# A change to a kernel

A Trainium2 kernel in Tile. Each change is traced through the code before it is run; then its result is given, and at the end why.

## The inputs

From the reference program:

~~~python
D_MODEL = 2048
BATCH = 1
SEQ = 512
DEPTH = 1
MIX_WIDTH = D_MODEL
DIFF_WIDTH = MIX_WIDTH // 2
MLA_WIDTH = MIX_WIDTH - DIFF_WIDTH
DH_DIFF = 64
DV_DIFF = 2 * DH_DIFF
H_DIFF = DIFF_WIDTH // DV_DIFF
QK_NOPE = 128
QK_ROPE = 64
QK_HEAD = QK_NOPE + QK_ROPE
V_MLA = 128
H_MLA = MLA_WIDTH // V_MLA
Q_LORA = 512
KV_LORA = 256
ROPE_THETA = 10000.0
D_FF = ((8 * D_MODEL + 3 * 256 - 1) // (3 * 256)) * 256
REL_BUCKETS = 32
REL_MAX_DIST = 128
Q_BLOCK = 128
EPS = 1e-6
Q_DIFF_COLS = H_DIFF * 2 * DH_DIFF
K_DIFF_COLS = H_DIFF * 2 * DH_DIFF
V_DIFF_COLS = H_DIFF * DV_DIFF
IN_COLS = Q_DIFF_COLS + K_DIFF_COLS + V_DIFF_COLS + Q_LORA + KV_LORA + QK_ROPE
kernel_name = "hybrid_diffattn_mla_adaln_encoder"
_drawn_inputs = setup_inputs
def setup_inputs(seed: int = 0) -> dict:
    key = jax.random.key(seed)
    ks = jax.random.split(key, 24)
    f32 = jnp.float32
    L = DEPTH
    def w(k, shape, fan_in, scale=1.0):
        return jax.random.normal(k, shape, f32) * (scale * fan_in ** -0.5)
    def gain(k, shape):
        return 1.0 + 0.02 * jax.random.normal(k, shape, f32)
    return {
        "x": jax.random.normal(ks[0], (BATCH, SEQ, D_MODEL), f32),
        "c": jax.random.normal(ks[1], (BATCH, D_MODEL), f32),
        "rel_bias": 0.5 * jax.random.normal(ks[2], (REL_BUCKETS, H_DIFF), f32),
        "w_ada": w(ks[3], (L, D_MODEL, 6 * D_MODEL), D_MODEL, 0.5),
        "b_ada": 0.1 * jax.random.normal(ks[4], (L, 6 * D_MODEL), f32),
        "g_norm1": gain(ks[5], (L, D_MODEL)),
        "w_in": w(ks[6], (L, D_MODEL, IN_COLS), D_MODEL),
        "g_q_diff": gain(ks[7], (L, DH_DIFF)),
        "g_k_diff": gain(ks[8], (L, DH_DIFF)),
        "lambda_vecs": 0.1 * jax.random.normal(ks[9], (L, 4, DH_DIFF), f32),
        "g_subln": gain(ks[10], (L, DV_DIFF)),
        "g_q_a": gain(ks[11], (L, Q_LORA)),
        "w_q_b": w(ks[12], (L, Q_LORA, H_MLA * QK_HEAD), Q_LORA),
        "g_kv_a": gain(ks[13], (L, KV_LORA)),
        "w_kv_b": w(ks[14], (L, KV_LORA, H_MLA * (QK_NOPE + V_MLA)), KV_LORA),
        "g_q_mla": gain(ks[15], (L, QK_HEAD)),
        "g_k_mla": gain(ks[16], (L, QK_HEAD)),
        "w_out": w(ks[17], (L, MIX_WIDTH, D_MODEL), MIX_WIDTH),
        "g_norm2": gain(ks[18], (L, D_MODEL)),
        "w_gate": w(ks[19], (L, D_MODEL, D_FF), D_MODEL),
        "w_up": w(ks[20], (L, D_MODEL, D_FF), D_MODEL),
        "w_down": w(ks[21], (L, D_FF, D_MODEL), D_FF),
    }
def setup_inputs(seed=0):
    import zlib
    import numpy as np
    out = dict(_drawn_inputs(seed))
    spreads = {}
    factors = {'rel_bias': 3.503,
     'g_norm1': 8.0,
     'g_q_diff': 8.0,
     'g_k_diff': 8.0,
     'lambda_vecs': 8.0,
     'g_subln': 24.239,
     'g_q_a': 8.0,
     'w_q_b': 3.462,
     'g_kv_a': 8.0,
     'g_q_mla': 8.0,
     'g_k_mla': 8.0,
     'g_norm2': 8.0}
    for name, (base, spread) in spreads.items():
        noise = np.random.default_rng([zlib.crc32(name.encode()), seed]).standard_normal(out[name].shape)
        drawn = base * np.exp(spread * noise) if base else spread * noise
        out[name] = __import__('jax').numpy.asarray(drawn.astype(out[name].dtype))
    for name, factor in factors.items():
        out[name] = (out[name] * factor).astype(out[name].dtype)
    return out
~~~

## The kernel

This version passes the check below.

~~~python
import math
from contextlib import ExitStack
import numpy as np
import concourse.bass as bass
import concourse.tile as tile
from concourse import mybir
from concourse._compat import with_exitstack
F32 = mybir.dt.float32
F32R = mybir.dt.float32r
AF = mybir.ActivationFunctionType
ALU = mybir.AluOpType
AX = mybir.AxisListType
PSUM = bass.MemoryType.PSUM
DRAM = bass.MemoryType.DRAM
P = 128
D = 2048
S = 512
NT = S // P
KC = D // P
H = 8
DFF = 5632
QL = 512
KVL = 256
ROPE = 64
NOPE = 128
QKH = 192
EPS = 1e-6
LAMBDA_INIT = 0.8 - 0.6 * math.exp(-0.3 * 0)
ORDERED = {mybir.EngineType.PE}
N_SLOTS = 45
FIRST = 4
BLOCKS = ((0, 2), (2, 2), (4, 4), (8, 4), (12, 4))
PARTS = (4, 4, 4, 4, 3, 3)
class Weights:
    def __init__(self, nc, pool, plan):
        self.nc, self.pool, self.plan = nc, pool, plan
        self.raw, self.parts, self.at = {}, {}, 0
        self.flip = 0
    def load(self, i):
        if i >= len(self.plan) or i in self.raw or i in self.parts:
            return
        _, shape, srcs, _ = self.plan[i]
        n = int(np.prod(shape))
        raw = self.pool.tile([P, 1024], F32, tag="raw", bufs=3, name="raw")
        if len(srcs.shape) == 3:
            self.nc.sync.dma_start(out=raw[:, :n].rearrange("p (k n) -> p k n", k=shape[0]), in_=srcs)
        else:
            rv = raw[:, :n].rearrange("p (k s n) -> p k s n", k=shape[0], s=3)
            for k in range(shape[0]):
                self.nc.sync.dma_start(out=rv[:, k], in_=srcs[:, k])
        self.raw[i] = raw
    def split(self, i):
        if i >= len(self.plan) or i in self.parts:
            return
        self.load(i)
        nc = self.nc
        _, shape, _, eng = self.plan[i]
        n = int(np.prod(shape))
        raw = self.raw.pop(i)
        hi = self.pool.tile([P, 1024], F32R, tag="hi", bufs=2, name="hi")
        lo = self.pool.tile([P, 1024], F32R, tag="lo", bufs=2, name="lo")
        nc.scalar.copy(out=hi[:, :n], in_=raw[:, :n])
        if eng == "alt":
            self.flip ^= 1
            eng = "dve" if self.flip else "pool"
        e = nc.vector if eng == "dve" else nc.gpsimd
        e.tensor_tensor(out=lo[:, :n], in0=raw[:, :n], in1=hi[:, :n].bitcast(F32), op=ALU.subtract)
        self.parts[i] = tuple(w[:, :n].rearrange("p (k n) -> p k n", k=shape[0]) for w in (hi, lo))
    def get(self, key):
        i = self.at
        assert self.plan[i][0] == key, (self.plan[i][0], key)
        self.at += 1
        self.split(i)
        self.load(i + 1)
        self.split(i + 1)
        self.load(i + 2)
        return self.parts.pop(i)
class Filler:
    def __init__(self, gen):
        self.gen, self.debt, self.done = gen, 0.0, False
    def run(self, us):
        self.debt += us
        while self.debt > 0 and not self.done:
            t = next(self.gen, None)
            if t is None:
                self.done = True
            elif t == 0:
                self.debt = 0
            else:
                self.debt -= t
    def until(self, cond):
        while not cond() and not self.done:
            if next(self.gen, None) is None:
                self.done = True
    def finish(self):
        self.until(lambda: False)
def weight_plan(a):
    w_in = a["w_in"][0]
    qkv = w_in[:, 0:3 * H * P].rearrange("(k p) (s n) -> p k s n", p=P, s=3)
    plan = []
    def rows(w, r0, nk, c0, n):
        return w[r0:r0 + nk * P, c0:c0 + n].rearrange("(k p) n -> p k n", p=P)
    def add_in(h, j):
        plan.append((("in", h, j), [2, 384], qkv[:, 2 * j:2 * j + 2, :, h * P:(h + 1) * P], "pool"))
    for k0, nk in BLOCKS:
        for h in range(FIRST):
            for j in range(k0 // 2, (k0 + nk) // 2):
                add_in(h, j)
    for h in range(FIRST, H):
        for j in range(KC // 2):
            add_in(h, j)
    c0 = 3 * H * P
    for i in range(2):
        for j in range(KC // 4):
            plan.append((("cq", i, j), [4, 256], rows(w_in, j * 512, 4, c0 + i * 256, 256), "pool"))
    for j in range(KC // 2):
        plan.append((("ckv", j), [2, 320], rows(w_in, j * 256, 2, c0 + QL, 320), "pool"))
    def add_out(b, j0, j1):
        for j in range(j0, j1):
            plan.append((("out", b, j), [2, 512], rows(a["w_out"][0], j * 256, 2, b * 512, 512), "alt"))
    for pr in range(4):
        for j in range(2):
            plan.append((("qb", pr, j), [2, 384], rows(a["w_q_b"][0], j * 256, 2, pr * 384, 384), "pool"))
        plan.append((("kvb", pr), [2, 512], rows(a["w_kv_b"][0], 0, 2, pr * 512, 512), "pool"))
        if pr == 1:
            add_out(2, 0, 4)
        elif pr == 3:
            add_out(3, 0, 4)
    add_out(0, 0, 8)
    add_out(1, 0, 8)
    add_out(2, 4, 8)
    add_out(3, 4, 8)
    def pair(j):
        for k4 in range(4):
            for n in ("gate", "up"):
                plan.append(((n, j, k4), [4, 256], rows(a["w_" + n][0], k4 * 512, 4, j * 256, 256), "alt"))
    j = 0
    pair(0)
    for i, n in enumerate(PARTS):
        for q in range(1, n):
            pair(j + q)
        if i + 1 < len(PARTS):
            pair(j + n)
        for b in range(4):
            for q in range(n):
                plan.append((("down", b, j + q), [2, 512], rows(a["w_down"][0], (j + q) * 256, 2, b * 512, 512),
                             "alt"))
        j += n
    return plan
@with_exitstack
def hybrid_layer(ctx, tc, a, out):
    nc = tc.nc
    act, dve, pool, pe, sp = nc.scalar, nc.vector, nc.gpsimd, nc.tensor, nc.sync
    w_ada = a["w_ada"][0].rearrange("(p q) n -> p q n", q=KC)
    b_ada = a["b_ada"]
    x = a["x"][0]
    const = ctx.enter_context(tc.tile_pool(name="const", bufs=1))
    big = ctx.enter_context(tc.tile_pool(name="big", bufs=1))
    wp = ctx.enter_context(tc.tile_pool(name="wp", bufs=1))
    psum = ctx.enter_context(tc.tile_pool(name="psum", bufs=4, space=PSUM))
    dram = ctx.enter_context(tc.tile_pool(name="dram", bufs=1, space=DRAM))
    W = Weights(nc, wp, weight_plan(a))
    def open_pool(name):
        p = tc.tile_pool(name=name, bufs=1, reuse_waits="tile")
        return p, p.__enter__()
    def close_pool(p):
        p[0].__exit__(None, None, None)
    def slot(name, dt=F32R):
        return big.tile([P, S], dt, tag="A", bufs=N_SLOTS, name=name)
    def bank(tag, name):
        return psum.tile([P, 512], F32, tag=tag, name=name)
    turn, spare = [0], ["tmp"]
    def next_tag():
        turn[0] ^= 1
        return "tmp" if turn[0] else "acc"
    def f(ap):
        return ap.bitcast(F32)
    def tsl(t):
        return slice(t * P, (t + 1) * P)
    def mm3(o, ah, al, bh, bl, start, stop):
        pe.matmul(o, ah, bh, start=start, stop=False)
        pe.matmul(o, al, bh, start=False, stop=False)
        pe.matmul(o, ah, bl, start=False, stop=stop)
    ident = const.tile([P, P], F32, name="ident")
    sp.dma_start(out=ident, in_=a["ident"])
    c_col = const.tile([P, KC], F32, name="c_col")
    sp.dma_start(out=c_col, in_=a["c"][0].rearrange("(p q) -> p q", q=KC))
    act.activation(c_col, c_col, AF.Silu)
    ones = const.tile([P, 1], F32, name="ones")
    dve.memset(ones, 1.0)
    ones_r = const.tile([P, P], F32R, name="ones_r")
    act.activation(ones_r, ident, AF.Identity, scale=0.0, bias=ones)
    mhalf = const.tile([P, 4 * NT], F32, name="mhalf")
    dve.memset(mhalf, -0.5)
    def rsqrt(dst, src, scale, eps=EPS):
        n = src.shape[-1]
        pool.tensor_scalar(out=dst, in0=src, scalar1=scale, scalar2=eps, op0=ALU.mult, op1=ALU.add)
        pool.tensor_tensor(out=dst, in0=dst, in1=mhalf[:, :n], op=ALU.pow)
    sh = open_pool("sh")
    st = open_pool("st")
    stage = st[1].tile([P, P], F32, name="stage")
    (C_G1, C_BSH1, C_BSC1, C_G2, C_BSH2, C_BSC2, C_SUB, C_GQ, C_GK, C_QM, C_KM, C_QA, C_KVA, N_SMALL) = (
        0, 16, 32, 48, 64, 80, 96, 97, 98, 99, 100, 101, 105, 107)
    small = const.tile([P, N_SMALL], F32, name="small")
    def rows(r, src, n):
        sp.dma_start(out=stage[r:r + n, :], in_=src.rearrange("(r n) -> r n", n=P))
    N_FIRST = 48
    rows(C_G1, a["g_norm1"][0], 16)
    rows(C_BSH1, b_ada[0, 0:2 * D], 32)
    def scol(c, n=1):
        return small[:, c:c + n]
    anti = const.tile([P, P], F32, name="anti")
    G1 = const.tile([P, KC], F32, name="G1")
    SH1 = const.tile([P, KC], F32, name="SH1")
    G2 = const.tile([P, KC], F32, name="G2")
    SH2 = const.tile([P, KC], F32, name="SH2")
    nlam = const.tile([P, 1], F32, name="nlam")
    vecd = dram.tile([H, 1024], F32, name="vecd")
    rowd = dram.tile([1, D], F32, name="rowd")
    def ada_sum(raws, accs, col0, width, nq, bias=None):
        acc = accs()
        if bias is not None:
            pool.memset(acc[:, :width], 0.0)
            sp.dma_start(out=acc[0:1, :width], in_=bias)
        for j in range(KC // nq):
            raw = raws()
            raw = raw[:, :nq * width].rearrange("p (q n) -> p q n", q=nq)
            sp.dma_start(out=raw, in_=w_ada[:, nq * j:nq * (j + 1), col0:col0 + width])
            for i in range(nq):
                q = nq * j + i
                if bias is None and q == 0:
                    dve.tensor_scalar(out=acc[:, :width], in0=raw[:, i, :width], scalar1=c_col[:, 0:1], scalar2=None,
                                      op0=ALU.mult)
                else:
                    dve.scalar_tensor_tensor(out=acc[:, :width], in0=raw[:, i, :width], scalar=c_col[:, q:q + 1],
                                             in1=acc[:, :width], op0=ALU.mult, op1=ALU.add)
            yield None
        yield acc
    def ada_scale_shift(raws, accs, p_scale, p_shift, k0, nk, G, SH, cg, cbs, cbh, wait, nq=None):
        ks = slice(k0, k0 + nk)
        sums = []
        for part in (p_scale, p_shift):
            acc = None
            for acc in ada_sum(raws, accs, part * D + k0 * P, nk * P, nq or 8 // nk):
                if acc is None:
                    yield None
            sums.append(acc)
        for _ in range(wait):
            yield None
        ps = bank(spare[0], "ps_ada")
        for i, acc in enumerate(sums):
            for m in range(nk):
                pe.matmul(ps[:, i * nk + m:i * nk + m + 1], acc[:, tsl(m)], ones, start=True, stop=True)
        dve.tensor_tensor(out=G[:, ks], in0=ps[:, 0:nk], in1=scol(cbs + k0, nk), op=ALU.add)
        dve.tensor_tensor(out=G[:, ks], in0=G[:, ks], in1=scol(cg + k0, nk), op=ALU.mult)
        dve.tensor_tensor(out=SH[:, ks], in0=ps[:, nk:2 * nk], in1=scol(cbh + k0, nk), op=ALU.add)
        yield None
    def ada_row(raws, accs, part, c0, width, nq, tag, emit):
        acc = None
        col0 = part * D + c0
        for acc in ada_sum(raws, accs, col0, width, nq, b_ada[0:1, col0:col0 + width]):
            if acc is None:
                yield None
        ah, al = accs(F32R), accs(F32R)
        act.copy(out=ah[:, :width], in_=acc[:, :width])
        dve.tensor_tensor(out=al[:, :width], in0=acc[:, :width], in1=f(ah)[:, :width], op=ALU.subtract)
        yield None
        ps = bank(tag or spare[0], "ps_row")
        pe.matmul(ps[:, :width], ones_r, ah[:, :width], start=True, stop=False)
        pe.matmul(ps[:, :width], ones_r, al[:, :width], start=False, stop=True)
        emit(ps[:, :width], c0, width)
        yield None
    def raws0():
        return st[1].tile([P, 1024], F32, tag="araw", bufs=5, name="araw")
    def accs0(dt=F32):
        return st[1].tile([P, 512], dt, tag="acc", bufs=4, name="adaacc")
    ssq1 = st[1].tile([P, NT, 4], F32, name="ssq1")
    rstd1 = st[1].tile([P, NT], F32, name="rstd1")
    xs = [[slot("xs", F32) for _ in range(4)] for _ in range(NT)]
    for t in range(NT):
        for b in range(4):
            sp.dma_start(out=xs[t][b], in_=x[t * P:(t + 1) * P, b * 512:(b + 1) * 512])
    ps = bank("tmp", "ps_small")
    pe.transpose(ps[:, :N_FIRST], stage[:N_FIRST, :], ident[:N_FIRST, :N_FIRST])
    dve.tensor_copy(out=small[:, :N_FIRST], in_=ps[:, :N_FIRST])
    dve.tensor_scalar(out=scol(C_BSC1, 16), in0=scol(C_BSC1, 16), scalar1=1.0, scalar2=None, op0=ALU.add)
    stage2 = st[1].tile([P, P], F32, name="stage2")
    def load_small():
        def rows(r, src, n):
            act.dma_start(out=stage2[r - N_FIRST:r - N_FIRST + n, :], in_=src.rearrange("(r n) -> r n", n=P))
        act.dma_start(out=anti, in_=a["anti"])
        rows(C_G2, a["g_norm2"][0], 16)
        rows(C_BSH2, b_ada[0, 3 * D:5 * D], 32)
        rows(C_SUB, a["g_subln"][0], 1)
        for r, g in ((C_GQ, "g_q_diff"), (C_GK, "g_k_diff")):
            act.dma_start(out=stage2[r - N_FIRST:r - N_FIRST + 1, :].rearrange("r (a b) -> r a b", a=2),
                         in_=a[g][0:1, :].unsqueeze(1).broadcast_to([1, 2, 64]))
        rows(C_QM, a["g_q_mla"][0, 0:NOPE], 1)
        rows(C_KM, a["g_k_mla"][0, 0:NOPE], 1)
        rows(C_QA, a["g_q_a"][0], 4)
        rows(C_KVA, a["g_kv_a"][0], 2)
    def use_small():
        n = N_SMALL - N_FIRST
        ps = bank(spare[0], "ps_small")
        pe.transpose(ps[:, :n], stage2[:n, :], ident[:n, :n])
        dve.tensor_copy(out=small[:, N_FIRST:], in_=ps[:, :n])
        for c, n, s1, op in ((C_BSC2, 16, 1.0, ALU.add), (C_SUB, 1, 1.0 - LAMBDA_INIT, ALU.mult),
                             (C_GQ, 1, 0.125, ALU.mult), (C_QM, 1, QKH ** -0.5, ALU.mult)):
            dve.tensor_scalar(out=scol(c, n), in0=scol(c, n), scalar1=s1, scalar2=None, op0=op)
    for t in range(NT):
        for b in range(4):
            sq = st[1].tile([P, 512], F32, tag="sq", bufs=2, name="sq1")
            act.activation(sq, xs[t][b], AF.Square, accum_out=ssq1[:, t, b:b + 1])
        dve.tensor_reduce(out=rstd1[:, t:t + 1], in_=ssq1[:, t, :], axis=AX.X, op=ALU.add)
        rsqrt(rstd1[:, t:t + 1], rstd1[:, t:t + 1], 1.0 / D)
        for b in range(4):
            dve.tensor_scalar(out=xs[t][b], in0=xs[t][b], scalar1=rstd1[:, t:t + 1], scalar2=None, op0=ALU.mult)
    xnT = []
    for kc in range(KC):
        ps = bank("tmp", "ps_x")
        for t in range(NT):
            pe.transpose(ps[:, tsl(t)], xs[t][kc // 4][:, tsl(kc % 4)], ident)
        xt = slot("xnT", F32)
        act.copy(out=xt, in_=ps)
        xnT.append(xt)
    hT = [None] * KC
    def modulation(k0, nk):
        yield from ada_scale_shift(raws0, accs0, 1, 0, k0, nk, G1, SH1, C_G1, C_BSC1, C_BSH1, 2)
        for kc in range(k0, k0 + nk):
            hh, hl = slot("hh"), slot("hl")
            xt = xnT[kc]
            dve.tensor_scalar(out=xt, in0=xt, scalar1=G1[:, kc:kc + 1], scalar2=SH1[:, kc:kc + 1],
                              op0=ALU.mult, op1=ALU.add)
            act.copy(out=hh, in_=xt)
            pool.tensor_tensor(out=hl, in0=xt, in1=f(hh), op=ALU.subtract)
            hT[kc] = (hh, hl)
            yield None
    def raw_tile(name="raw_in"):
        return sh[1].tile([P, 384], F32, tag="rin", bufs=16, name=name)
    def project(pss, lhs, width, chunks, k0=0, n=None, first=True, last=True, fine=False):
        n = len(lhs) if n is None else n
        kc = k0
        for key in chunks:
            wh, wl = W.get(key)
            nk = wh.shape[1]
            def mm(t, i):
                hh, hl = lhs[kc + i]
                mm3(pss[t][:, :width], hh[:, tsl(t)], hl[:, tsl(t)], wh[:, i], wl[:, i],
                    first and kc + i == k0, last and kc + i == k0 + n - 1)
            if kc + nk < k0 + n:
                for i in range(nk):
                    for t in range(NT):
                        mm(t, i)
                        if fine:
                            yield 3 * width * 0.000424
                    if not fine:
                        yield 12 * width * 0.000424
            else:
                for t in range(NT):
                    for i in range(nk):
                        mm(t, i)
                    if t % 2 or fine:
                        yield (1 if fine else 2) * 3 * nk * width * 0.000424
            kc += nk
    raw_in = {}
    def head_block(h, k0, nk, tag):
        pss = [bank(tag, "ps_in") for _ in range(NT)]
        yield from project(pss, hT, 384, [("in", h, j) for j in range(k0 // 2, (k0 + nk) // 2)], k0, nk)
        if k0 == 0:
            raw_in[h] = [raw_tile() for _ in range(NT)]
        for t in range(NT):
            if k0 == 0:
                act.copy(out=raw_in[h][t], in_=pss[t][:, :384])
            elif t % 2 and k0 + nk < KC:
                tm = st[1].tile([P, 512], F32, tag="sq", bufs=2, name="tm")[:, :384]
                act.copy(out=tm, in_=pss[t][:, :384])
                pool.tensor_tensor(out=raw_in[h][t], in0=raw_in[h][t], in1=tm, op=ALU.add)
            else:
                dve.tensor_tensor(out=raw_in[h][t], in0=raw_in[h][t], in1=pss[t][:, :384], op=ALU.add)
    def block(key, chunks, width):
        pss = [bank("acc", "ps_in") for _ in range(NT)]
        yield from project(pss, hT, width, chunks)
        while len(raw_in) >= FIRST:
            yield 0
        r = [raw_tile() for _ in range(NT)]
        for t in range(NT):
            act.copy(out=r[t][:, :width], in_=pss[t][:, :width])
        raw_in[key] = r
    for _ in modulation(*BLOCKS[0]):
        pass
    for i, (k0, nk) in enumerate(BLOCKS):
        final = i + 1 == len(BLOCKS)
        side = iter(()) if final else modulation(*BLOCKS[i + 1])
        steps = (16 + 4 + (0 if final else BLOCKS[i + 1][1])) / (FIRST * nk * 0.85)
        due = 0.0
        for h in range(1 if final else FIRST):
            tag = next_tag()
            spare[0] = "tmp" if tag == "acc" else "acc"
            for _ in head_block(h, k0, nk, tag):
                due += steps
                while due >= 1:
                    next(side, None)
                    due -= 1
        for _ in side:
            pass
        if i == 1:
            load_small()
        if i == 2:
            use_small()
    close_pool(st)
    wk = open_pool("wk")
    def t2(name):
        return wk[1].tile([P, S], F32R, tag="T2", bufs=n_t2, name=name)
    def p2(name):
        return wk[1].tile([P, S], F32, tag="P", bufs=n_p, name=name)
    def sm(n, tag, bufs=4):
        return const.tile([P, n], F32, tag=tag, bufs=bufs, name=tag)
    def at2(name):
        return wk[1].tile([P, S], F32R, tag=name, bufs=2, name=name)
    def dup_tile(name):
        return sh[1].tile([P, 2, 2, 64], F32, tag="dup", bufs=8, name=name)
    def split_v(src, own=False):
        vv = (wk if own else sh)[1].tile([P, 2, P], F32R, tag="v", bufs=2 if own else 8, name="v")
        act.copy(out=vv[:, 0, :], in_=src)
        dve.tensor_tensor(out=vv[:, 1, :], in0=src, in1=f(vv)[:, 0, :], op=ALU.subtract)
        return vv
    def split_t(ps, hi, lo, gain=None, r=slice(0, P)):
        if gain is None:
            act.copy(out=hi, in_=ps)
            dve.tensor_tensor(out=lo, in0=ps[r], in1=f(hi)[r], op=ALU.subtract)
        else:
            act.activation(hi, ps, AF.Copy, scale=small[:, gain:gain + 1])
            dve.scalar_tensor_tensor(out=lo, in0=ps[r], scalar=small[r, gain:gain + 1], in1=f(hi)[r],
                                     op0=ALU.mult, op1=ALU.subtract)
        return hi, lo
    def stacked(srcs, kind, new, gain=None, perm=None):
        ps = bank("tmp", "ps_" + kind)
        for t in range(NT):
            pe.transpose(ps[:, tsl(t)], srcs[t].rearrange("p a b -> p (a b)"), ident if perm is None else perm)
        hi = new(kind + "2")
        if kind == "q":
            return split_t(ps, hi, hi[64:128, :], gain, slice(64, 128))
        return split_t(ps, hi, new("kl")[0:64, :], gain, slice(0, 64))
    n_t2, n_p, n_sq = 6, 6, 384
    lv = slot("lv", F32)[:, :256].rearrange("p (a b) -> p a b", a=4)
    sp.dma_start(out=lv, in_=a["lambda_vecs"].broadcast_to([P, 4, 64]))
    le = sm(2, "le", 1)
    lp = slot("lp", F32)[:, :128].rearrange("p (a b) -> p a b", a=2)
    dve.tensor_tensor(out=lp, in0=lv[:, 0:4:2, :], in1=lv[:, 1:4:2, :], op=ALU.mult)
    dve.tensor_reduce(out=le, in_=lp, axis=AX.X, op=ALU.add)
    act.activation(le, le, AF.Exp)
    dve.tensor_tensor(out=nlam, in0=le[:, 1:2], in1=le[:, 0:1], op=ALU.subtract)
    dve.tensor_scalar(out=nlam, in0=nlam, scalar1=-LAMBDA_INIT, scalar2=None, op0=ALU.add)
    rb = slot("rb", F32)[0:32, :H]
    sp.dma_start(out=rb, in_=a["rel_bias"])
    for i in range(2):
        oh = slot("oh", F32)
        sp.dma_start(out=oh[0:32, :], in_=a["onehot"][:, i * 512:(i + 1) * 512])
        ps = bank("tmp", "ps_vec")
        pe.matmul(ps[0:H, :], rb, oh[0:32, :], start=True, stop=True)
        vec = slot("vec", F32)
        dve.tensor_copy(out=vec[0:H, :], in_=ps[0:H, :])
        sp.dma_start(out=vecd[:, i * 512:(i + 1) * 512], in_=vec[0:H, :])
    cs = slot("cs", F32)[:, :256].rearrange("p (t s n) -> p t s n", t=NT, s=2)
    sp.dma_start(out=cs, in_=a["rope"].rearrange("(t p) (s n) -> p t s n", p=P, s=2))
    tabs = []
    for i, g in enumerate(("g_q_mla", "g_k_mla")):
        gr = slot("gr", F32)[:, :64].rearrange("p (s n) -> p s n", s=2)
        sp.dma_start(out=gr, in_=a[g][0:1, NOPE:].rearrange("o (s n) -> o s n", s=2).broadcast_to([P, 2, 32]))
        if i == 0:
            pool.tensor_scalar(out=gr, in0=gr, scalar1=QKH ** -0.5, scalar2=None, op0=ALU.mult)
        tc_, ts_ = [sh[1].tile([P, NT, 2, 32], F32, tag="tab", bufs=4, name="tab") for _ in range(2)]
        for h2 in range(2):
            pool.tensor_tensor(out=tc_[:, :, h2, :], in0=cs[:, :, 0, :],
                               in1=gr[:, h2, :].unsqueeze(1).broadcast_to([P, NT, 32]), op=ALU.mult)
            pool.tensor_tensor(out=ts_[:, :, h2, :], in0=cs[:, :, 1, :],
                               in1=gr[:, 1 - h2, :].unsqueeze(1).broadcast_to([P, NT, 32]), op=ALU.mult)
        pool.tensor_scalar(out=ts_[:, :, 0, :], in0=ts_[:, :, 0, :], scalar1=-1.0, scalar2=None, op0=ALU.mult)
        tabs.append((tc_, ts_))
    mixT = [None] * KC
    def diff_norm(h):
        raw = raw_in.pop(h)
        ssq = sm(NT * 4, "ssq", 2)
        rs = sm(NT * 4, "rs", 2)
        for t in range(NT):
            sq = wk[1].tile([P, n_sq], F32, tag="sq", bufs=2, name="sq")[:, :256]
            act.activation(sq, raw[t][:, 0:256], AF.Square)
            dve.tensor_reduce(out=ssq[:, 4 * t:4 * t + 4], in_=sq.rearrange("p (a b) -> p a b", a=4), axis=AX.X,
                              op=ALU.add)
        rsqrt(rs, ssq, 1.0 / 64)
        qd, kd, v = [], [], []
        for t in range(NT):
            for which, dst in ((0, qd), (1, kd)):
                d = dup_tile("qd")
                src = raw[t][:, which * P:(which + 1) * P].rearrange("p (a b) -> p a b", a=2)
                r = rs[:, 4 * t + 2 * which:4 * t + 2 * which + 2]
                pool.tensor_tensor(out=d, in0=src.unsqueeze(2).broadcast_to([P, 2, 2, 64]),
                                   in1=r.unsqueeze(2).unsqueeze(3).broadcast_to([P, 2, 2, 64]), op=ALU.mult)
                dst.append(d)
            v.append(split_v(raw[t][:, 256:384]))
        return qd, kd, v
    strips = {}
    def load_strip(h):
        strip = wk[1].tile([P, 896], F32, tag="strip", bufs=1, name="strip")
        sp.dma_start(out=strip, in_=bass.AP(vecd.tensor, vecd.offset + h * 1024, [[1, P], [1, 896]]))
        return strip
    def diff_attention(h, qd, kd, v, after):
        strip = load_strip(h) if h == 0 else strips.pop(h)
        Q, K = [], []
        for c in range(2):
            Q.append(stacked([q[:, c] for q in qd], "q", t2, C_GQ, anti)[0])
            K.append(stacked([k[:, c] for k in kd], "k", t2, C_GK))
            yield
        st4, zT = {}, []
        def scores(qt):
            Pm = []
            stt = sm(4, "st")
            for c in range(2):
                ps = bank("tmp", "ps_s")
                pe.matmul(ps, Q[c][:, tsl(qt)], K[c][0], start=True, stop=False)
                pe.matmul(ps, Q[c][0:64, tsl(qt)], K[c][1], start=False, stop=True)
                pm = p2("pm")
                o = 384 - 128 * qt
                dve.tensor_tensor_reduce(out=pm, in0=ps, in1=strip[:, o:o + 512], scale=-1.0, scalar=3.0e38,
                                         op0=ALU.add, op1=ALU.min, accum_out=stt[:, c:c + 1])
                act.activation(pm, pm, AF.Exp, scale=-1.0, bias=stt[:, c:c + 1], accum_out=stt[:, 2 + c:3 + c])
                Pm.append(pm)
            cf = sm(2, "cf")
            dve.reciprocal(out=cf[:, 0:1], in_=stt[:, 3:4])
            dve.scalar_tensor_tensor(out=cf[:, 0:1], in0=cf[:, 0:1], scalar=stt[:, 2:3], in1=nlam,
                                     op0=ALU.mult, op1=ALU.mult)
            dve.scalar_tensor_tensor(out=cf[:, 1:2], in0=stt[:, 2:3], scalar=EPS, in1=stt[:, 2:3],
                                     op0=ALU.mult, op1=ALU.mult)
            dve.scalar_tensor_tensor(out=Pm[0], in0=Pm[1], scalar=cf[:, 0:1], in1=Pm[0],
                                     op0=ALU.mult, op1=ALU.add)
            st4[qt] = [Pm[0], cf]
        def trans(qt):
            ps = bank("tmp", "ps_aT")
            for kt in range(NT):
                pe.transpose(ps[:, tsl(kt)], st4[qt][0][:, tsl(kt)], ident)
            st4[qt] += split_t(ps, at2("aTh"), at2("aTl"))
        def values(qt):
            _, cf, ah, al = st4.pop(qt)
            pz = bank("tmp", "ps_z")
            for kt in range(NT):
                pe.matmul(pz[:, 0:256], ah[:, tsl(kt)], v[kt].rearrange("p a b -> p (a b)"), start=(kt == 0),
                          stop=False)
            for kt in range(NT):
                pe.matmul(pz[:, 0:128], al[:, tsl(kt)], v[kt][:, 0, :], start=False, stop=(kt == NT - 1))
            zb = wk[1].tile([P, P], F32, tag="zb", bufs=1, name="zb")
            act.copy(out=zb, in_=pz[:, 128:256])
            z = wk[1].tile([P, P], F32, tag="z", bufs=4, name="z")
            dve.tensor_tensor(out=z, in0=pz[:, 0:128], in1=zb, op=ALU.add)
            zs = sm(2, "zs")
            act.activation(zb, z, AF.Square, accum_out=zs[:, 0:1])
            pool.tensor_scalar(out=zs[:, 0:1], in0=zs[:, 0:1], scalar1=1.0 / P, scalar2=None, op0=ALU.mult)
            pool.tensor_tensor(out=zs[:, 0:1], in0=zs[:, 0:1], in1=cf[:, 1:2], op=ALU.add)
            pool.tensor_tensor(out=zs[:, 1:2], in0=zs[:, 0:1], in1=mhalf[:, 0:1], op=ALU.pow)
            pool.tensor_tensor(out=z, in0=z, in1=zs[:, 1:2].broadcast_to([P, P]), op=ALU.mult)
            zT.append(z)
        yield
        scores(0)
        yield
        scores(1)
        yield
        after()
        for qt in range(NT):
            trans(qt)
            if qt + 2 < NT:
                scores(qt + 2)
                if qt + 3 == NT and h + 1 < H:
                    strips[h + 1] = load_strip(h + 1)
            yield
            values(qt)
        yield
        yield
        def last():
            ps = bank("tmp", "ps_zT")
            for qt in range(NT):
                pe.transpose(ps[:, tsl(qt)], zT[qt], anti)
            mixT[h] = split_t(ps, slot("mh"), slot("ml"), C_SUB)
        tails.append(last)
    tails = []
    epsq = const.tile([P, NT], F32, name="epsq")
    sskpe = const.tile([P, NT], F32, name="sskpe")
    kpe = sh[1].tile([P, NT, 64], F32, name="kpe")
    latT = {}
    def rope(dst, src, tb, t, nh):
        tmp = sh[1].tile([P, 2, 2, 32], F32, tag="rt", bufs=1, name="rt")
        s4 = src.rearrange("p h (s n) -> p h s n", s=2)
        o4 = dst.rearrange("p h (s n) -> p h s n", s=2)
        for i in range(2):
            pool.tensor_tensor(out=tmp[:, :nh, i, :], in0=s4[:, :, 1 - i, :],
                               in1=tb[1][:, t, i, :].unsqueeze(1).broadcast_to([P, nh, 32]), op=ALU.mult)
        pool.tensor_tensor(out=o4, in0=s4, in1=tb[0][:, t].unsqueeze(1).broadcast_to([P, nh, 2, 32]), op=ALU.mult)
        pool.tensor_tensor(out=o4, in0=o4, in1=tmp[:, :nh], op=ALU.add)
    def latents():
        cqa, cqb, ckv = raw_in.pop("cq0"), raw_in.pop("cq1"), raw_in.pop("ckv")
        def ssq(src, dst):
            sq = wk[1].tile([P, n_sq], F32, tag="sq", bufs=2, name="sq")[:, :256]
            act.activation(sq[:, :src.shape[-1]], src, AF.Square, accum_out=dst)
        def columns(name, src, gains):
            for k in range(2):
                ps = bank("acc", "ps_l")
                for t in range(NT):
                    pe.transpose(ps[:, tsl(t)], src[t][:, tsl(k)], ident)
                latT[name].append(split_t(ps, slot(name + "h"), slot(name + "l"), gains + k))
                yield 0.44
        rkv = sm(NT, "rkv", 1)
        part = sm(NT, "cqpart", 1)
        for t in range(NT):
            ssq(ckv[t][:, :KVL], rkv[:, t:t + 1])
        rsqrt(rkv, rkv, 1.0 / KVL)
        for t in range(NT):
            pool.tensor_tensor(out=ckv[t][:, :KVL], in0=ckv[t][:, :KVL], in1=rkv[:, t:t + 1].broadcast_to([P, KVL]),
                               op=ALU.mult)
        latT["cq"], latT["ckv"] = [], []
        yield from columns("cq", cqa, C_QA)
        yield from columns("cq", cqb, C_QA + 2)
        yield from columns("ckv", ckv, C_KVA)
        for t in range(NT):
            ssq(cqa[t][:, :256], epsq[:, t:t + 1])
            ssq(cqb[t][:, :256], part[:, t:t + 1])
            ssq(ckv[t][:, KVL:KVL + ROPE], sskpe[:, t:t + 1])
            rope(kpe[:, t:t + 1, :], ckv[t][:, KVL:KVL + ROPE].unsqueeze(1), tabs[1], t, 1)
        pool.tensor_tensor(out=epsq, in0=epsq, in1=part, op=ALU.add)
        pool.tensor_scalar(out=epsq, in0=epsq, scalar1=EPS / QL, scalar2=EPS * EPS, op0=ALU.mult, op1=ALU.add)
    pairs = {}
    def mla_project(pr):
        pss = [bank("acc", "ps_in") for _ in range(NT)]
        yield from project(pss, latT["cq"], 384, [("qb", pr, 0), ("qb", pr, 1)], fine=True)
        qn, qp = [], []
        rs = sm(2 * NT, "rsq", 3)
        for t in range(NT):
            q = raw_tile("qm")
            dve.tensor_copy(out=q, in_=pss[t][:, :384])
            q = q.rearrange("p (h n) -> p h n", h=2)
            qn.append(q)
            d = dup_tile("qpe")
            rope(d[:, :, 0, :], q[:, :, NOPE:], tabs[0], t, 2)
            pool.tensor_copy(out=d[:, :, 1, :], in_=d[:, :, 0, :])
            qp.append(d)
        for t in range(NT):
            sq = wk[1].tile([P, n_sq], F32, tag="sq", bufs=2, name="sqm").rearrange("p (a b) -> p a b", a=2)
            act.activation(sq, qn[t], AF.Square)
            dve.tensor_reduce(out=rs[:, 2 * t:2 * t + 2], in_=sq, axis=AX.X, op=ALU.add)
        rs2 = rs.rearrange("p (t h) -> p t h", t=NT)
        pool.tensor_scalar(out=rs, in0=rs, scalar1=1.0 / QKH, scalar2=None, op0=ALU.mult)
        pool.tensor_tensor(out=rs2, in0=rs2, in1=epsq.unsqueeze(2).broadcast_to([P, NT, 2]), op=ALU.add)
        pool.tensor_tensor(out=rs, in0=rs, in1=mhalf[:, :2 * NT], op=ALU.pow)
        pss = [bank("acc", "ps_in") for _ in range(NT)]
        yield from project(pss, latT["ckv"], 512, [("kvb", pr)], fine=True)
        kn, kp, v = [], [], []
        rk = sm(2 * NT, "rsk", 2)
        for t in range(NT):
            pv = pss[t].rearrange("p (h s n) -> p h s n", h=2, s=2)
            sq = wk[1].tile([P, n_sq], F32, tag="sq", bufs=2, name="sqm")[:, :256].rearrange("p (a b) -> p a b", a=2)
            act.activation(sq, pv[:, :, 0, :], AF.Square)
            dve.tensor_reduce(out=rk[:, 2 * t:2 * t + 2], in_=sq, axis=AX.X, op=ALU.add)
            vr = sh[1].tile([P, 2, P], F32, tag="v", bufs=8, name="vr")
            act.copy(out=vr, in_=pv[:, :, 1, :])
            v.append(vr)
            k = raw_tile("kn")[:, :256].rearrange("p (h n) -> p h n", h=2)
            dve.tensor_copy(out=k, in_=pv[:, :, 0, :])
            kn.append(k)
        rk2 = rk.rearrange("p (t h) -> p t h", t=NT)
        pool.tensor_tensor(out=rk2, in0=rk2, in1=sskpe.unsqueeze(2).broadcast_to([P, NT, 2]), op=ALU.add)
        rsqrt(rk, rk, 1.0 / QKH)
        for t in range(NT):
            r = rk[:, 2 * t:2 * t + 2].unsqueeze(2)
            pool.tensor_tensor(out=kn[t], in0=kn[t], in1=r.broadcast_to([P, 2, P]), op=ALU.mult)
            d = dup_tile("kpt")
            pool.tensor_tensor(out=d, in0=kpe[:, t:t + 1, :].unsqueeze(1).broadcast_to([P, 2, 2, 64]),
                               in1=r.unsqueeze(3).broadcast_to([P, 2, 2, 64]), op=ALU.mult)
            kp.append(d)
        pairs[pr] = (qn, qp, kn, kp, v, rs)
    class MlaHead:
        def __init__(self, g):
            self.g, self.hh = g, g % 2
            self.qn, self.qp, self.kn, self.kp, self.v, self.rs = pairs[g // 2]
            self.P, self.vs, self.aT = [], [], []
        def operands(self, i):
            hh = self.hh
            if i < 2:
                srcs, gain, name = ((self.qn, C_QM, "qT"), (self.kn, C_KM, "kT"))[i]
                ps = bank("tmp", "ps_" + name)
                for t in range(NT):
                    pe.transpose(ps[:, tsl(t)], srcs[t][:, hh, :NOPE], ident)
                r = split_t(ps, t2(name + "h"), t2(name + "l"), gain)
                if i == 0:
                    self.qT = r
                else:
                    self.kT = r
            elif i == 2:
                self.qr, _ = stacked([q[:, hh] for q in self.qp], "q", slot)
            else:
                self.kr = stacked([k[:, hh] for k in self.kp], "k", slot)
        def scores(self, qt):
            qs = tsl(qt)
            ps = bank("tmp", "ps_s")
            mm3(ps, self.qT[0][:, qs], self.qT[1][:, qs], *self.kT, True, False)
            pe.matmul(ps, self.qr[:, qs], self.kr[0], start=False, stop=False)
            pe.matmul(ps, self.qr[0:64, qs], self.kr[1], start=False, stop=True)
            stt = sm(4, "st")
            dve.tensor_reduce(out=stt[:, 0:1], in_=ps, axis=AX.X, op=ALU.max, negate=True)
            pm = p2("pm")
            r = self.rs[:, 2 * qt + self.hh:2 * qt + self.hh + 1]
            dve.tensor_tensor(out=stt[:, 0:1], in0=stt[:, 0:1], in1=r, op=ALU.mult)
            act.activation(pm, ps, AF.Exp, scale=r, bias=stt[:, 0:1], accum_out=stt[:, 1:2])
            dve.reciprocal(out=stt[:, 2:3], in_=stt[:, 1:2])
            dve.tensor_scalar(out=pm, in0=pm, scalar1=stt[:, 2:3], scalar2=None, op0=ALU.mult)
            self.P.append(pm)
        def trans(self, kt):
            ps = bank("tmp", "ps_aT")
            for qt in range(NT):
                pe.transpose(ps[:, tsl(qt)], self.P[qt][:, tsl(kt)], ident)
            self.aT.append(split_t(ps, at2("aTh"), at2("aTl")))
            self.vs.append(split_v(self.v[kt][:, self.hh, :], True))
        def values(self, kt):
            if kt == 0:
                self.pz = bank("tmp", "ps_z")
            v = self.vs.pop(0)
            mm3(self.pz, v[:, 0, :], v[:, 1, :], *self.aT.pop(0), kt == 0, kt == NT - 1)
            if kt == NT - 1:
                mixT[H + self.g] = split_t(self.pz, slot("mh"), slot("ml"))
    def fill_diff():
        for h in range(1, FIRST):
            yield from head_block(h, *BLOCKS[-1], "acc")
            ready.add(h)
        for h in range(FIRST, H):
            yield from block(h, [("in", h, j) for j in range(KC // 2)], 384)
            ready.add(h)
        for i in range(2):
            yield from block(f"cq{i}", [("cq", i, j) for j in range(KC // 4)], 256)
        yield from block("ckv", [("ckv", j) for j in range(KC // 2)], KVL + ROPE)
        yield from latents()
        yield from mla_project(0)
    ready = {0}
    fill = Filler(fill_diff())
    def slot_of(dt=F32):
        return slot("ada", dt)
    def gate1():
        def emit(ps, c0, width):
            row = slot_of()
            dve.tensor_copy(out=row[0:1, :width], in_=ps[0:1, :])
            sp.dma_start(out=rowd[0:1, c0:c0 + width], in_=row[0:1, :width])
        for c0 in range(0, D, 512):
            yield from ada_row(slot_of, slot_of, 2, c0, 512, 1, "tmp", emit)
    g1 = gate1()
    cur = diff_norm(0)
    nxt = []
    for h in range(H):
        def after():
            if h + 1 < H:
                fill.until(lambda: h + 1 in ready)
                nxt.append(diff_norm(h + 1))
        for i, _ in enumerate(diff_attention(h, *cur, after)):
            fill.run(DIFF_FILL)
            for _ in range(2):
                next(g1, None)
            if i == 1 and len(tails) > 0:
                tails.pop(0)()
        if nxt:
            cur = nxt.pop()
    fill.finish()
    for _ in g1:
        pass
    while tails:
        tails.pop(0)()
    close_pool(wk)
    wk = open_pool("wkm")
    n_t2, n_p, n_sq = 8, 6, 384
    def out_half(b):
        pss = [bank("acc", "ps_o") for _ in range(NT)]
        yield from project(pss, mixT, 512, [("out", b, j) for j in range(4)], 0, H, last=(b > 1), fine=True)
        if b > 1:
            half[b] = [slot("half", F32) for _ in range(NT)]
            for t in range(NT):
                act.copy(out=half[b][t], in_=pss[t])
        else:
            half[b] = pss
    def fill_mla():
        for pr in range(1, 4):
            yield from mla_project(pr)
            if pr != 2:
                yield from out_half({1: 2, 3: 3}[pr])
            while pr not in started:
                yield 0
        yield from out_half(0)
    def second_modulation(raws, accs, k0, k1, nq):
        for k in range(k0, k1, 4):
            yield from ada_scale_shift(raws, accs, 4, 3, k, 4, G2, SH2, C_G2, C_BSC2, C_BSH2, 6, nq)
            G2_done[0] = k // 4 + 1
    half = {}
    G2_done = [0]
    spare[0] = "tmp"
    mod2 = second_modulation(slot_of, slot_of, 0, MOD_EARLY, 1)
    started = set()
    fill = Filler(fill_mla())
    heads = [MlaHead(0)]
    for i in range(4):
        heads[0].operands(i)
    for g in range(H + 1):
        cur = heads[g] if g < H else None
        prev = heads[g - 1] if g > 0 else None
        if g % 2 == 0:
            started.add(g // 2)
            fill.debt = 0.0
        for step in STEPS.split():
            kind, i = step[0], int(step[1:] or 0)
            if kind == "F":
                if g < H:
                    fill.run(MLA_FILL[g] / STEPS.count("F"))
                    next(mod2, None)
                    if i:
                        next(mod2, None)
            elif kind == "o":
                if g < H - 1:
                    if i == 0:
                        fill.until(lambda: (g + 1) // 2 in pairs)
                        heads.append(MlaHead(g + 1))
                    heads[g + 1].operands(i)
            elif kind == "s":
                if cur:
                    cur.scores(i)
            elif prev:
                (prev.trans if kind == "t" else prev.values)(i)
    fill.finish()
    close_pool(wk)
    close_pool(sh)
    fp = ctx.enter_context(tc.tile_pool(name="fp", bufs=1, reuse_waits="tile"))
    x1 = [[fp.tile([P, 512], F32, tag="x1", bufs=16, name="x1") for _ in range(4)] for _ in range(NT)]
    gt2 = fp.tile([P, D], F32, name="gt2")
    ssq2 = fp.tile([P, NT, 4], F32, name="ssq2")
    rstd2 = fp.tile([P, NT], F32, name="rstd2")
    rB = fp.tile([P, S], F32, name="rB")
    x1T = [None] * KC
    def tmp(name):
        return fp.tile([P, S], F32, tag="tmp", bufs=4, name=name)
    def raws2():
        return fp.tile([P, 1024], F32, tag="araw", bufs=3, name="araw")
    def accs2(dt=F32):
        return fp.tile([P, 512], dt, tag="adaacc", bufs=3, name="adaacc")
    wo = open_pool("wo")
    gt1 = wo[1].tile([P, D], F32, name="gt1")
    def residual(pss, b, t, gt):
        cs = slice(b * 512, (b + 1) * 512)
        tm = tmp("tm")
        dve.tensor_tensor(out=tm, in0=pss[t], in1=gt[:, cs], op=ALU.mult)
        dve.tensor_tensor(out=x1[t][b], in0=x1[t][b], in1=tm, op=ALU.add)
    def transposes(b, tag):
        pss = [bank(tag, "ps_xT") for _ in range(4)]
        for t in range(NT):
            for k in range(4):
                pe.transpose(pss[k][:, tsl(t)], x1[t][b][:, tsl(k)], ident)
        for k in range(4):
            s = slot("x1T", F32)
            act.copy(out=s, in_=pss[k])
            x1T[b * 4 + k] = s
    for _ in mod2:
        pass
    mod2 = second_modulation(raws2, accs2, MOD_EARLY, KC, 2)
    turn[0] = 1
    due = 0.0
    for b in range(4):
        tag = next_tag()
        spare[0] = "tmp" if tag == "acc" else "acc"
        if b == 0:
            assert tag == "acc"
            pss = half[0]
        else:
            pss = [bank(tag, "ps_o") for _ in range(NT)]
        j0 = 0 if b == 1 else 4
        for i, _ in enumerate(project(pss, mixT, 512, [("out", b, j) for j in range(j0, 8)], 2 * j0, KC - 2 * j0,
                                      first=(b > 0))):
            if b == 0 and i == 1:
                sp.dma_start(out=gt1, in_=rowd[0:1, :].broadcast_to([P, D]))
            if b == 0 and i < 8:
                for t in range(2 * (i % 2), 2 * (i % 2) + 2):
                    sp.dma_start(out=x1[t][i // 2], in_=x[t * P:(t + 1) * P, i // 2 * 512:(i // 2 + 1) * 512])
            if b == 1 and i % 2 and i < 16:
                b2, t = 2 + i // 8, i % 8 // 2
                pool.tensor_tensor(out=half[b2][t], in0=half[b2][t], in1=gt1[:, b2 * 512:(b2 + 1) * 512], op=ALU.mult)
                pool.tensor_tensor(out=x1[t][b2], in0=x1[t][b2], in1=half[b2][t], op=ALU.add)
            due += MOD_PACE[b]
            while due >= 1:
                due -= 1
                next(mod2, None)
            if i == 2 and b > 0:
                transposes(b - 1, spare[0])
        for t in range(NT):
            residual(pss, b, t, gt1)
            sq = tmp("sq")
            act.activation(sq, x1[t][b], AF.Square, accum_out=ssq2[:, t, b:b + 1])
            if b == 3:
                dve.tensor_reduce(out=rstd2[:, t:t + 1], in_=ssq2[:, t, :], axis=AX.X, op=ALU.add)
                rsqrt(rstd2[:, t:t + 1], rstd2[:, t:t + 1], 1.0 / D)
    while G2_done[0] < 3:
        next(mod2)
    transposes(3, tag)
    ps = bank(spare[0], "ps_r")
    for t in range(NT):
        pe.matmul(ps[:, tsl(t)], rstd2[:, t:t + 1].broadcast_to([P, P]), ident, start=True, stop=True)
        act.copy(out=rB[:, tsl(t)], in_=ps[:, tsl(t)])
    h2T = [None] * KC
    def second_norm(k0):
        while G2_done[0] <= k0 // 4:
            next(mod2)
        for kc in range(k0, k0 + 4):
            xt = x1T[kc]
            dve.scalar_tensor_tensor(out=xt, in0=xt, scalar=G2[:, kc:kc + 1], in1=rB, op0=ALU.mult, op1=ALU.mult)
            hh, hl = slot("h2h"), slot("h2l")
            act.activation(hh, xt, AF.Identity, bias=SH2[:, kc:kc + 1])
            dve.scalar_tensor_tensor(out=hl, in0=xt, scalar=SH2[:, kc:kc + 1], in1=f(hh), op0=ALU.add,
                                     op1=ALU.subtract)
            h2T[kc] = (hh, hl)
    second_norm(0)
    close_pool(wo)
    ax = ctx.enter_context(tc.tile_pool(name="ax", bufs=1, reuse_waits="tile"))
    def gate2():
        def emit(ps, c0, width):
            dve.tensor_copy(out=gt2[:, c0:c0 + width], in_=ps)
        for c0 in range(0, D, 512):
            yield from ada_row(raws2, accs2, 5, c0, 512, 2, None, emit)
    def gate_up(j, extra, side=iter(())):
        tag = next_tag()
        spare[0] = "tmp" if tag == "acc" else "acc"
        pg = [bank(tag, "ps_g") for _ in range(2)]
        pu = [bank(tag, "ps_u") for _ in range(2)]
        for k4 in range(4):
            for n, pp in (("gate", pg), ("up", pu)):
                wh, wl = W.get((n, j, k4))
                if n == "gate" and j == 0 and k4 < 3:
                    second_norm(4 * k4 + 4)
                for i in range(4):
                    kc = k4 * 4 + i
                    hh, hl = h2T[kc]
                    for m in range(2):
                        mm3(pp[m], wh[:, i, tsl(m)], wl[:, i, tsl(m)], hh, hl, kc == 0, kc == KC - 1)
                    if i % 2 and G2_done[0] < 4:
                        next(mod2, None)
                if G2_done[0] == 4:
                    next(side, None)
        r = []
        for m in range(2):
            sg = tmp("sg")
            act.activation(sg, pg[m], AF.Silu)
            dve.tensor_tensor(out=sg, in0=sg, in1=pu[m], op=ALU.mult)
            if extra:
                ah, al = [ax.tile([P, S], F32R, tag="ax", bufs=8, name="ax") for _ in range(2)]
            else:
                ah, al = slot("ah"), slot("al")
            act.copy(out=ah, in_=sg)
            dve.tensor_tensor(out=al, in0=sg, in1=f(ah), op=ALU.subtract)
            r.append((ah, al))
        return r
    def down(j0, acts, last):
        for b in range(4):
            tag = next_tag()
            pss = [bank(tag, "ps_d") for _ in range(NT)]
            for _ in project(pss, acts, 512, [("down", b, j0 + q) for q in range(len(acts) // 2)]):
                pass
            for t in range(NT):
                residual(pss, b, t, gt2)
                if last:
                    sp.dma_start(out=out[0, t * P:(t + 1) * P, b * 512:(b + 1) * 512], in_=x1[t][b])
    side = gate2()
    j = 0
    pend = gate_up(0, True, side)
    for i, n in enumerate(PARTS):
        acts = pend
        for q in range(1, n):
            acts = acts + gate_up(j + q, False, side)
        for _ in side:
            pass
        if i + 1 < len(PARTS):
            pend = gate_up(j + n, True)
        down(j, acts, i + 1 == len(PARTS))
        j += n
DIFF_FILL = 2.8
MOD_EARLY = 8
MOD_PACE = (0.5, 1.2, 1.2, 1.2)
STEPS = "s0 F t0 F1 t1 s1 v0 F t2 F1 v1 t3 s2 F v2 F1 o0 v3 o1 F o2 o3 s3 F1"
MLA_FILL = (16, 18, 16, 0, 16, 18, 12, 12)
_INS = ["x", "c", "rel_bias", "w_ada", "b_ada", "g_norm1", "w_in", "g_q_diff", "g_k_diff", "lambda_vecs", "g_subln",
        "g_q_a", "w_q_b", "g_kv_a", "w_kv_b", "g_q_mla", "g_k_mla", "w_out", "g_norm2", "w_gate", "w_up", "w_down"]
def _constants():
    rel = np.arange(1024) - 511
    n = np.abs(rel)
    bucket = np.zeros(1024, np.int64)
    for i, first in enumerate((1, 2, 3, 4, 5, 6, 7, 8, 12, 16, 23, 32, 46, 64, 91)):
        bucket[n >= first] = i + 1
    bucket[rel > 0] += 16
    onehot = (np.arange(32)[:, None] == bucket[None, :]).astype(np.float32)
    inv = np.float32(1.0) / np.float32(10000.0) ** (np.arange(0, ROPE, 2, dtype=np.float32) / np.float32(ROPE))
    inv[[5, 27]] = np.nextafter(inv[[5, 27]], np.float32(0))
    ang = (np.arange(S, dtype=np.float32)[:, None] * inv[None, :]).astype(np.float64)
    rope = np.concatenate([np.cos(ang), np.sin(ang)], axis=1).astype(np.float32)
    return {"ident": np.eye(P, dtype=np.float32), "anti": np.eye(P, dtype=np.float32)[::-1].copy(), "onehot": onehot, "rope": rope}
def kernel(**inputs):
    import concourse.bacc as _bacc
    from concourse.bass_utils import run_bass_kernel_spmd as _run
    nc = _bacc.Bacc("TRN2", target_bir_lowering=False, num_devices=1)
    arrays, aps = {}, {}
    given = {n: np.ascontiguousarray(inputs[n]) for n in _INS}
    given.update(_constants())
    for name, v in given.items():
        arrays[f"in_{name}_dram"] = v
        aps[name] = nc.dram_tensor(f"in_{name}_dram", v.shape, mybir.dt.from_np(v.dtype), kind="ExternalInput").ap()
    out = nc.dram_tensor("out_0_dram", (1, S, D), F32, kind="ExternalOutput").ap()
    with tile.TileContext(nc) as tc:
        with tc.manual_schedule(engines=ORDERED):
            hybrid_layer(tc, aps, out)
    r = _run(nc, [arrays], core_ids=[0])
    return r.results[0]["out_0_dram"]
~~~

## The check

Each version is built for the chip and then run in the instruction-level simulator with its race detector on. The run must end, and the outputs must be finite and agree with the reference within bounds. A version can fail by a data race, a semaphore race, a deadlock, NaN or inf, wrong values, a read of memory that it has not written, or a refusal by the build. The simulator fills memory that was never written with NaN and refuses most reads of bytes that still belong to an earlier tile. Tile gives a tile its slot at its first write; tiles of one tag take their slots in the order in which the code first writes them, while other ready work may be reordered; a deadlock over slots is found when the kernel is built.

## Change 1, to the kernel above

~~~diff
--- before.py
+++ after.py
@@ -833,7 +833,6 @@
     gt2 = fp.tile([P, D], F32, name="gt2")
     ssq2 = fp.tile([P, NT, 4], F32, name="ssq2")
     rstd2 = fp.tile([P, NT], F32, name="rstd2")
-    rB = fp.tile([P, S], F32, name="rB")
     x1T = [None] * KC
     def tmp(name):
         return fp.tile([P, S], F32, tag="tmp", bufs=4, name=name)
@@ -901,7 +900,7 @@
     ps = bank(spare[0], "ps_r")
     for t in range(NT):
         pe.matmul(ps[:, tsl(t)], rstd2[:, t:t + 1].broadcast_to([P, P]), ident, start=True, stop=True)
-        act.copy(out=rB[:, tsl(t)], in_=ps[:, tsl(t)])
+    rB = ps
     h2T = [None] * KC
     def second_norm(k0):
         while G2_done[0] <= k0 // 4:
@@ -979,7 +978,7 @@
         j += n
 DIFF_FILL = 2.8
 MOD_EARLY = 8
-MOD_PACE = (0.5, 1.2, 1.2, 1.2)
+MOD_PACE = (0.8, 1.3, 1.3, 0.3)
 STEPS = "s0 F t0 F1 t1 s1 v0 F t2 F1 v1 t3 s2 F v2 F1 o0 v3 o1 F o2 o3 s3 F1"
 MLA_FILL = (16, 18, 16, 0, 16, 18, 12, 12)
 _INS = ["x", "c", "rel_bias", "w_ada", "b_ada", "g_norm1", "w_in", "g_q_diff", "g_k_diff", "lambda_vecs", "g_subln",
~~~

### Trace

1. The diff, hunk by hunk.
- Hunk 1 removes the SBUF tile `rB` [128, 512] fp32 from pool `fp`, freeing 2 KiB per partition.
- Hunk 2 removes four `act.copy` calls and binds `rB = ps`, the PSUM tile `ps_r` of tag `spare[0]`.
- Hunk 3 changes `MOD_PACE`, which moves the steps of `mod2` and its `ps_ada` banks within the `b` loop.

2. Writers and operand of `rB`. Four matmuls write `ps[:, tsl(t)]` for t = 0..3, columns 0 to 511, all 128 partitions, each with `start=True, stop=True`. The Trainium skill, "PSUM — Partial Sum Buffer", states that such a start clears bits, not data, so all four blocks stay. It also allows VectorE one tensor input from PSUM. In `scalar_tensor_tensor(out=xt, in0=xt, scalar=G2[...], in1=rB)`, `xt` and `G2` are SBUF and `rB` is the one fp32 PSUM read. The operand is legal.

3. Tags. With `turn[0] = 1` before the loop, `next_tag()` gives acc, tmp, acc, tmp for b = 0..3. After the loop `tag` is "tmp" and `spare[0]` is "acc". So `ps_r` is an "acc" tile, and the pool has `bufs=4` per tag. `gate_up(0)` flips `turn` to 0 and takes "acc" for `pg[0]`, `pg[1]`, `pu[0]`, `pu[1]`. That is four more "acc" tiles.

4. Lifetimes. `ps_r` used to end with the copies. It now lives until its last reader, `second_norm(12)`, traced in `gate_up(0)` at k4 = 2 by `second_norm(4 * k4 + 4)`. The trips run as follows:
- k4 = 0, gate: `second_norm(4)` reads `ps_r`. At i = 0, `pg[0]` and `pg[1]` are first written, so live "acc" tiles number 3.
- k4 = 0, up, i = 0: `pu[0]` is first written (4 live), then `pu[1]` (5 live).
- k4 = 1: `second_norm(8)` reads `ps_r`.
- k4 = 2: `second_norm(12)` reads `ps_r`.
- k4 = 3: `stop` at kc = 15; only afterwards are `pg` and `pu` read.

So `pu[1]` can only take the slot of `ps_r`, and its first matmul waits for all 16 DVE reads.

5. Can those reads finish while TensorE stands at `pu[1]`, k4 = 0? `ORDERED` holds PE alone, so DVE work may move ahead. The reads need `x1T` (written before `ps_r`) and `G2[:, 12:16]`. `G2` comes from PE matmuls into `ps_ada`, so it matters where the second `ps_ada` is traced.

6. Steps of `mod2`, blocks k = 8 and 12, nq = 2. Each `ada_sum` gives 16/2 = 8 steps, so 16 for two parts, plus 6 of `wait`, plus 1 holding the matmuls: 23 per block. Step 23 holds the matmuls of block 8, and step 24 sets `G2_done` to 3. Step 46 holds those of block 12, and step 47 sets 4.

7. Yields of `project`, two `kc` per chunk: a non-final chunk yields 2, and the final chunk yields 2 (t = 1, 3). That gives 8, 16, 8, 8 for b = 0..3.
- Old pace: 4 + 19.2 + 9.6 + 9.6 = 42.4, so step 46 fell inside `gate_up(0)`.
- New pace: 6.4, then 27.2, 37.6 and 40.0, so 39 or 40 steps with float rounding.

`G2_done` is 3 after the loop, and `while G2_done[0] < 3` adds nothing.

8. Steps inside `gate_up(0)`: `if i % 2 and G2_done[0] < 4: next(mod2)` gives two per weight chunk. From 40, the count is 42 after gate k4 = 0, 44 after up k4 = 0, and 46 after gate k4 = 1. From 39, step 46 falls in up k4 = 1. Either way the `ps_ada` matmuls of block 12 are traced after the first write of `pu[1]`. They use tag "tmp", so they have a slot but stand later in PE order.

9. The cycle. The `pu[1]` matmul needs the release of `ps_r`. That release needs `second_norm(12)`, which needs `G2[:, 12:16]`. That needs the `ps_ada` matmuls, which ordered PE issues after the `pu[1]` matmul. No line closes this.

10. Remaining places. The pace puts step 23 in b = 1, where `spare[0]` is "acc". At yield i, the count is 6.4 + 1.3(i + 1), which reaches 23 at i = 12. The "acc" transposes were traced at i = 2 and their copies free the slots without later PE work. SBUF use shrinks. The removed copies take with them ScalarE's wait on the matmuls and DVE's wait on the copies; Tile now tracks DVE against `ps_r` directly.

11. Forecast. The operand is legal and fully written, and no race is found. Five live "acc" tiles on four slots, with the release depending on later PE matmuls, form a cycle on every schedule. It should be found as a deadlock over slots when the kernel is built, before any value is compared.

Verdict before the run: it deadlocks (chance of passing: 5 in 100).

### Result

The version deadlocked.

~~~text
DeadlockException: Deadlock detected!
Tile adaacc_10470 (needed by I-10472, InstTensorCopy from kernel.py::265) is waiting for a slot of tag 'adaacc' (without tag= or offset=, a tile's tag is its name) of pool 'fp' (bufs=3); all of that tag's slots are held by adaacc_10157, adaacc_9450, adaacc_9627.
Tile araw_10661 (needed by I-10662, InstDMACopy from kernel.py::228) is waiting for a slot of tag 'araw' (without tag= or offset=, a tile's tag is its name) of pool 'fp' (bufs=3); all of that tag's slots are held by araw_10541, araw_10575, araw_10609.
Tile ps_u_9984 (needed by I-10044, InstMatmult from kernel.py::181) is waiting for a slot of tag 'acc' of pool 'psum' (bufs=4); all of that tag's slots are held by ps_g_9981, ps_g_9982, ps_r_9952, ps_u_9983.
Tile hi_10065 (needed by I-10067, InstTensorCopy from kernel.py::62) is waiting for a slot of tag 'hi' (without tag= or offset=, a tile's tag is its name) of pool 'wp' (bufs=2); all of that tag's slots are held by hi_10035, hi_9985.
Tile raw_10168 (needed by I-10169, InstDMACopy from kernel.py::46) is waiting for a slot of tag 'raw' (without tag= or offset=, a tile's tag is its name) of pool 'wp' (bufs=3); all of that tag's slots are held by raw_10039, raw_10069, raw_10131.
If the tiles on a line above must be live at the same time, raise bufs= for their tag or give some of them another tag.
  line 1010, in kernel: with tile.TileContext(nc) as tc:
~~~

## Trying a fix

Step 9 found it: `ps_u_9984` is `pu[1]`, blocked on tag 'acc' by `ps_g_9981`, `ps_g_9982`, `ps_u_9983` and `ps_r_9952`. The other waits follow. `rB = ps` set it off; `ps_r` must leave the tag that `gate_up(0)` fills.

~~~diff
--- before.py
+++ after.py
@@ -898,5 +898,5 @@
         next(mod2)
     transposes(3, tag)
-    ps = bank(spare[0], "ps_r")
+    ps = bank(tag, "ps_r")
     for t in range(NT):
         pe.matmul(ps[:, tsl(t)], rstd2[:, t:t + 1].broadcast_to([P, P]), ident, start=True, stop=True)
~~~

`tag` is "tmp" here. The four transposes before `ps_r` free their slots through ScalarE copies. During `gate_up(0)`, "tmp" holds only `ps_r` and the block 12 `ps_ada`, so TensorE passes `pu[1]` and reaches those matmuls. `second_norm(12)` then releases `ps_r` before `gate_up(1)` needs four "tmp" slots, with no later TensorE work required. The trace order is unchanged. The remaining risk is a fault that the build failure hid, such as a slot or PSUM read problem. Chance of passing: 91 in 100.

The patched version passed the check.

The run confirms that moving `ps_r` to "tmp" clears the deadlock with PSUM `rB` and the new `MOD_PACE` kept; the patched version was not run on a chip. The patch cures the fault for the check. In exchange, `ps_r` waits for a copy of `transposes(3, tag)`. "`ps_r` must leave the tag" is too strong: by the code, draining `mod2` before the transposes would also break the cycle (not run).

## Why change 1 failed

The rule, from the check and the message, is that a first write needs a free slot of its tag. A fifth tile on four slots must therefore wait for a release that does not itself need PE work placed after that write. In the earlier kernel the `act.copy` into SBUF `rB` freed `ps_r` without `G2`, before `gate_up(0)` filled the tag. With `rB = ps` kept, the old pace would reach 44 steps at `pu[1]`, still short of 46, so that version likely deadlocks too (not run).

On a chip. The build stops while the instructions are being ordered, so no program exists and nothing reaches a chip.

The trace in hindsight. Steps 4 and 9 decided it. The counts of steps 6 and 7 hold on recount: 23 steps per block, yields 8, 16, 8, 8, totals 42.4 and 40.0. The patched version still reads `rB` from PSUM, so the simulator and builder accept the operand of step 2.

To carry over. When a PSUM tile replaces an SBUF copy, follow it to its last reader and count the live tiles of its tag against `bufs`. If the count is over, check whether that reader depends on work that an ordered engine issues after the waiting first write.
